# A change to a kernel

A Trainium2 kernel in Tile. Each change is traced through the code before it is run; then its result is given, and at the end why.

## The inputs

From the reference program:

~~~python
D_MODEL = 1024
BATCH = 1
SEQ = 256
DEPTH = 2
N_A_LAYERS = DEPTH // 2
N_B_LAYERS = DEPTH - N_A_LAYERS
LRU_WIDTH = D_MODEL
LRU_HEADS = 8
LRU_BLOCK = LRU_WIDTH // LRU_HEADS
CONV_WIDTH = 4
LRU_C = 8.0
HEAD_DIM = 64
N_HEADS = D_MODEL // HEAD_DIM
N_KV_GROUPS = 4
HEADS_PER_GROUP = N_HEADS // N_KV_GROUPS
CMP_BLOCK = 32
CMP_STRIDE = 16
CMP_HIDDEN = 256
SLC_BLOCK = 64
SLC_TOPK = 16
N_LOCAL_BLOCKS = 2
WINDOW = 512
Q_BLOCK = 128
ROPE_THETA = 10000.0
FFN_HIDDEN = ((8 * D_MODEL // 3 + 255) // 256) * 256
EPS = 1e-6
NEG = -1e30
FORCE = 1e30
kernel_name = "yoco_rglru_nsa_hybrid"
_drawn_inputs = setup_inputs
def setup_inputs(seed: int = 0) -> dict:
    key = jax.random.key(seed)
    ks = jax.random.split(key, 26)
    def nrm(k, shape, scale):
        return jax.random.normal(k, shape, jnp.float32) * scale
    def gain(k, shape):
        return 1.0 + 0.02 * jax.random.normal(k, shape, jnp.float32)
    R, NA, NB = LRU_WIDTH, N_A_LAYERS, N_B_LAYERS
    u = jax.random.uniform(ks[7], (NA, R), jnp.float32, minval=0.9, maxval=0.999)
    s = u ** (1.0 / LRU_C)
    a_lambda = jnp.log(s) - jnp.log1p(-s)
    nq = N_HEADS * HEAD_DIM + 3 * N_HEADS
    return {
        "x": nrm(ks[0], (BATCH, SEQ, D_MODEL), 1.0),
        "a_norm": gain(ks[1], (NA, D_MODEL)),
        "a_w_in": nrm(ks[2], (NA, D_MODEL, 2 * R), D_MODEL ** -0.5),
        "a_conv_w": nrm(ks[3], (NA, CONV_WIDTH, R), CONV_WIDTH ** -0.5),
        "a_conv_b": nrm(ks[4], (NA, R), 0.01),
        "a_gate_w": nrm(ks[5], (NA, 2, LRU_HEADS, LRU_BLOCK, LRU_BLOCK), LRU_BLOCK ** -0.5),
        "a_gate_b": nrm(ks[6], (NA, 2, R), 0.01),
        "a_lambda": a_lambda,
        "a_w_out": nrm(ks[8], (NA, R, D_MODEL), R ** -0.5),
        "kv_norm": gain(ks[9], (D_MODEL,)),
        "kv_w": nrm(ks[10], (D_MODEL, 6 * N_KV_GROUPS * HEAD_DIM), D_MODEL ** -0.5),
        "k_norm": gain(ks[11], (3, HEAD_DIM)),
        "cmp_pos": nrm(ks[12], (2, CMP_BLOCK, HEAD_DIM), 0.02),
        "cmp_w1": nrm(ks[13], (2, CMP_BLOCK * HEAD_DIM, CMP_HIDDEN), (CMP_BLOCK * HEAD_DIM) ** -0.5),
        "cmp_b1": nrm(ks[14], (2, CMP_HIDDEN), 0.01),
        "cmp_w2": nrm(ks[15], (2, CMP_HIDDEN, HEAD_DIM), CMP_HIDDEN ** -0.5),
        "cmp_b2": nrm(ks[16], (2, HEAD_DIM), 0.01),
        "b_norm": gain(ks[17], (NB, D_MODEL)),
        "b_w_in": nrm(ks[18], (NB, D_MODEL, nq), D_MODEL ** -0.5),
        "b_gate_b": nrm(ks[19], (NB, 3 * N_HEADS), 0.01),
        "q_norm": gain(ks[20], (NB, HEAD_DIM)),
        "b_w_out": nrm(ks[21], (NB, N_HEADS * HEAD_DIM, D_MODEL), (N_HEADS * HEAD_DIM) ** -0.5),
        "f_norm": gain(ks[22], (DEPTH, D_MODEL)),
        "f_w_in": nrm(ks[23], (DEPTH, D_MODEL, 2 * FFN_HIDDEN), D_MODEL ** -0.5),
        "f_w_out": nrm(ks[24], (DEPTH, FFN_HIDDEN, D_MODEL), FFN_HIDDEN ** -0.5),
    }
def setup_inputs(seed=0):
    import zlib
    import numpy as np
    out = dict(_drawn_inputs(seed))
    spreads = {}
    factors = {'a_norm': 4.507,
     'a_gate_b': 8.0,
     'kv_norm': 8.0,
     'k_norm': 8.0,
     'cmp_pos': 27.107,
     'cmp_b1': 50.623,
     'cmp_b2': 30.491,
     'b_norm': 8.0,
     'b_gate_b': 60.504,
     'q_norm': 8.0,
     'f_norm': 2.819}
    for name, (base, spread) in spreads.items():
        noise = np.random.default_rng([zlib.crc32(name.encode()), seed]).standard_normal(out[name].shape)
        drawn = base * np.exp(spread * noise) if base else spread * noise
        out[name] = __import__('jax').numpy.asarray(drawn.astype(out[name].dtype))
    for name, factor in factors.items():
        out[name] = (out[name] * factor).astype(out[name].dtype)
    return out
~~~

## The kernel

This version passes the check below. Parts that the changes do not touch are left out, as marked.

~~~python
import math
import re
from contextlib import ExitStack
import numpy as np
import concourse.bass as bass
import concourse.tile as tile
from concourse import mybir
from concourse._compat import with_exitstack
F32 = mybir.dt.float32
F32R = mybir.dt.float32r
AF = mybir.ActivationFunctionType
ALU = mybir.AluOpType
AX = mybir.AxisListType
PSUM = bass.MemoryType.PSUM
P = 128
S = 256
D = 1024
KT = D // P
NT = S // P
HD = 64
NH = 16
G = 4
HG = 4
FH = 2816
FC = FH // 256
NCMP = 15
CSTRIDE = 16
CBLK = 32
EPS = 1e-6
NEG = -1e30
STREAM = (
    [1024] * 16 + [1024] * 8
    + [1024] * (6 * FC)
    + [1024] * 8 + [1072] * 8 + [1024] * 12 + [1024] * 8
    + [1024] * (6 * FC)
)
WT = 1072
KV0 = 24 + 6 * FC
Q0 = KV0 + 8
C0 = Q0 + 8
V0 = C0 + 4
# ... lines 42 to 49 stand in the diff
cp0 kp0 kc14 w99V kp0 w99 kc15 w100 kp0 ct011 ct000 ct011 kc16 kc17 ct000V kp0 w100 ct010 q00 ct010 kp0V kp1 w101V
kt00 kp1 q01 kt00 w101 kp1 q02 kt00 kp1 ct001 q03 cp1 ct001 ct101 ct100 w102V ct101 q10 w103 w102 kt01 w104 q11 w103
kp1 ct100 w104 q12 w105 bl0V q04 w105 q05 bl0V w106V bl0V q06 kt01V bl0 kp1V kt01 w106G bl0 q07 ct110 qp00 qg0 q13
qp01 qp00 bl0G ct110 qg0 q14 w107 qp01 q15 qp00 w107 qp00 qp01 w108 q16 qp00 qp01V w109 qg0 qp01 w108 q17 qp02 w109G
qp02 qt000 qp10 cm00a qt000 w110 qg1 qp10 qt010 cm01 qp02 qt010 qg1 w110 qr0 w111 ct111 s000t cm02 ct111 qg1 w111
qp02 w112 cm03 qp02 bl1V s000 s010m bl1 qp11 w112 qt011a s011t s000 bl1 v00 s010 bl1 qt011 v01 w113V qp10 bl1 qp11
qp10 v02 bl1G s010 qp10V kt10 cg0 s001 w113 qp12 qp11 cg0 v10 kt10 w114 s000 s001 s000 v11 cg0 s001 s011 w114G v12
s010 kt10 qp12 cg0 v03 w115 s010 s011 v13 cg0 vp0V w115G vp0 co0m s020 co0 vp1 w116V co0t qt021a w117 kt11a co0
qt021V qt100 s020 cm10t w116G qt100 kt11 s011 qp12V ck qt020m kt11 cm11 qp11 qp12V qt020 ck qp12 w117 s020 cm12 ck
s001 ck s001 cm13 vp1 qp11 ck s021m g ck cg1 ck qt120a s011 s020 cg1 s021 qt121a qt110 qt120 t000m qt121 qt111a cg1
s030t s021 qr1 t000V cs00a s030 cs03 cs01 t000 cg1 cs02 qt110 t010m cg1 cz0 t001m t010 s020 co1 s100 co1 cz0V s030
co1a co1 cz0 s021 s100 cz0 qt111 cv cz0 s030 t010 s031 s030 w118 cz0 t011m t001 cs10t s031 cz0 cs12 s100 cs11 t001
s021 cs13 cz0V cv s101 s100 cz0V s031 s100 t020a cv pt00m cz1 s110t s101 pt02a s102t pt00 t011 s110 pv00a s101 s031
t011 s031 s101 pt01m s102 t020 t021m s101 pt01 t030a t020 s102 s103m pt02V cz1 t031a pv00V t021 pv01a s102 s103 s110
s102 cz1 t021 s103 pt03 cz1 pv01V s111t s110 pv00 pv02 s110 pv00 pv01 cz1 s103 pv00 pt03 cz1 s103 t030 s112 s111
t031 pv02 cz1 t030 s111 t100 t101m t031 w118G t103a pv02 pv02 t102 pv01 cz1V t100 s111 pv03a pv01 t101 pv02 s112
w119 cz1 s113m t100 t102 s122 t101 t103 s111 pt10 s112 t102 s121m pv03V w119G s120t t103 pt10 s130 s113 pv10t s112
pv03 s113 pv03V s112 s120 w120 pv03 s113 s113V s120 o00 w120 pv10 t110m w121 t113 s121 o01 t110 w121G s120 s120V
s121 o02 t110 w122 s122 pt11m t112m pv10 pv10 w122G o03 pt11V t112 pv10 t113 t112 s123t s121 t113 t111m s121 s130
s131m t111 pt12 s122 o04 t111 pt12V s130 s123 pv11 s122 s131 s123 s122 s130 s131 s130 s123 s123V o10 pv11 s131 w123
pv11 s131 pv11V t120 pv11 t122 w123 t123m t122 s132m t120 t123V o11 w124 s132 o05 w124G t120 t122 t121 s133t t121V
s132 o12 t123 w125 s133 pt13m o13 s132 t121 w125G s133 pt13V pv12t s132V x1 s133 s133V w126 w127V t131m w127G pv12V
t132 pv12 pv12 t130m pv12 o06 t132V t130 t131 t130 w126G t133 t131 o07 t133 t132 t133 o14 on0 pv13 w128V on0 on0 on0
on0 o15 pv13 pv13 pv13 u pv13 u w128 u o16 u u o17 w129V u w129G on1 on1 on1 on1 on1
"""
def f32v(ap):
    return ap.bitcast(F32)
# ... lines 77 to 82 stand in the diff
        self.named = {"A": nc.scalar, "V": nc.vector, "G": nc.gpsimd}
        self.now = self.bank = ""
    def pick(self, default):
        return self.named.get(self.now, default)
    def copy(self, dst, src):
        if self.now == "V":
            self.nc.vector.tensor_copy(dst, src)
        else:
            self.nc.scalar.copy(dst, src)
    def scale(self, dst, src, col, default="A"):
        if (self.now or default) == "V":
            self.nc.vector.tensor_scalar(dst, src, col, None, ALU.mult)
        else:
            self.nc.scalar.activation(dst, src, AF.Copy, scale=col)
class Weights:
    def __init__(self, nc, on, pool, src, raws, parts):
        self.nc, self.on, self.pool, self.src = nc, on, pool, src
        self.bufs = raws, parts
        self.off = 0
        self.nload = 0
        self.raw = {}
        self.nsplit = 0
        self.parts = {}
        self.gain = {}
# ... lines 107 to 115 left out
    def pieces(self):
        nc = self.nc
        i = self.nsplit
        self.nsplit += 1
        w = STREAM[i]
        self.load(i + 1)
        t = self.raw.pop(i)
        h = self.pool.tile([P, WT], F32R, tag="wh", name=f"wh{i}", bufs=self.bufs[1])
        lo = self.pool.tile([P, WT], F32R, tag="wl", name=f"wl{i}", bufs=self.bufs[1])
        self.parts[i] = (h, lo)
        if i in self.gain:
            g = self.gain[i]
            n = g.shape[1]
            cs = [slice(k * w // n, (k + 1) * w // n) for k in range(n)]
            for k, c in enumerate(cs):
                self.on.scale(h[:, c], t[:, c], g[:, k:k + 1])
            yield
            for k, c in enumerate(cs):
                nc.vector.scalar_tensor_tensor(lo[:, c], t[:, c], g[:, k:k + 1], f32v(h[:, c]),
                                               ALU.mult, ALU.subtract)
        else:
            self.on.copy(h[:, :w], t[:, :w])
            yield
            self.on.pick(nc.gpsimd if i in LOW_ON_POOL else nc.vector).tensor_tensor(lo[:, :w], t[:, :w], f32v(h[:, :w]), ALU.subtract)
        self.load(i + 1 + self.bufs[0])
    def split(self, upto):
        while self.nsplit < min(upto, len(STREAM)):
            run(self.pieces())
    def get(self, i):
        self.split(i + 1)
        return self.parts[i]
@with_exitstack
def hybrid_trunk(ctx: ExitStack, tc: tile.TileContext, x, wsrc, gatew, gains, vecs, cvec, hvec, rope_c, rope_cc,
                 masks, sel, posT, w2d, out):
    nc = tc.nc
    V, A, T, GP = nc.vector, nc.scalar, nc.tensor, nc.gpsimd
# ... lines 152 to 154 left out
    const = ctx.enter_context(tc.tile_pool(name="const", bufs=1))
    wpool = ctx.enter_context(tc.tile_pool(name="wpool", bufs=1))
    psum = ctx.enter_context(tc.tile_pool(name="psum", bufs=1, space=PSUM))
    work = ctx.enter_context(tc.tile_pool(name="work", bufs=1))
    on = Engines(nc)
    def bank(tag, name):
        tag = {"m": "mm", "a": "acc", "t": "tp"}.get(on.bank, tag)
        return psum.tile([P, 512], F32, tag=tag, name=name, bufs={"mm": 2, "acc": 4, "tp": 2}[tag])
    def gain(i):
        g = work.tile([P, D], F32, tag="gain", name=f"gain{i}", bufs=1)
        nc.sync.dma_start(g, gains[i:i + 1, :].broadcast_to([P, D]))
        return g[:, 0:512], g[:, 512:1024]
    W = Weights(nc, on, wpool, wsrc, 4, 6)
    warm = const.tile([P, 1], F32, name="warm")
    V.memset(warm, 0.0)
    A.activation(warm, warm, AF.Exp)
    zero = const.tile([P, P], F32, name="zero")
    GP.memset(zero, 0.0)
    grow = work.tile([P, D], F32, tag="gain", name="grow", bufs=1)
    V.memset(grow, 0.0)
    GP.memset(zero[0:1, :], 1.0)
    hres = [const.tile([P, D], F32, name=f"hres{t}") for t in range(NT)]
    for t in range(NT):
        for i in range(2):
            c = slice(i * 512, (i + 1) * 512)
# ... lines 180 to 182 left out
    msk = const.tile([P, 128 + 32 + 2], F32, name="msk")
    nc.sync.dma_start(msk, masks[:, 0:162])
    vec = const.tile([P, 80], F32, name="vec")
    nc.sync.dma_start(vec, vecs)
    W.load(3)
    wps = bank("mm", "warmps").rearrange("p (a b) -> p a b", b=P)[:, 0:2]
    def warm_up(n):
        for _ in range(n):
            T.matmul(wps, zero, zero[:, None, :].to_broadcast([P, 2, P]), start=True, stop=True)
    warm_up(WARM[0])
    g0 = [bank("acc", f"g0{i}") for i in range(2)]
    for i in range(2):
        T.matmul(g0[i], zero, grow[:, i * 512:(i + 1) * 512], start=True, stop=True)
    warm_up(WARM[1])
    ident = msk[:, 0:128]
    mcmp = msk[:, 128:160].rearrange("p (t c) -> p t c", t=NT)
    vcmp = msk[:, 160:162]
    mhalf = const.tile([P, 16], F32, name="mhalf")
    GP.memset(mhalf, -0.5)
    for i in range(8):
        W.gain[KV0 + i] = vec[:, 64 + i:65 + i]
# ... lines 204 to 209 stand in the diff
        return [work.tile([P, KT, S], F32R, tag=f"u{c}", name=f"u{c}{nm}", bufs=2) for c in "hl"]
    def acc_pair(nm):
        return [bank("acc", f"acc{nm}_{n}") for n in range(2)]
    def residual(t, ps):
        for n in range(2):
            c = slice(n * 512, (n + 1) * 512)
            V.tensor_tensor(hres[t][:, c], hres[t][:, c], ps[n], ALU.add)
    xns = {}
    def norm_rows(t, g, nm):
        ss = work.tile([P, 4], F32, tag="ss", name=f"ss{nm}", bufs=4)
        xn = work.tile([P, D], F32, tag="xn", name=f"xn{nm}", bufs=2)
        xns[nm] = xn
        for i in range(2):
            c = slice(i * 512, (i + 1) * 512)
            A.activation(xn[:, c], hres[t][:, c], AF.Square, scale=1.0 / 32.0, accum_out=ss[:, i:i + 1])
        yield
        V.tensor_scalar(ss[:, 2:3], ss[:, 0:1], ss[:, 1:2], EPS, ALU.add, ALU.add)
        yield
        GP.tensor_tensor(ss[:, 3:4], ss[:, 2:3], mhalf[:, 0:1], ALU.pow)
        yield
        rs = ss[:, 3:4]
        for i in range(2):
            c = slice(i * 512, (i + 1) * 512)
            if g is None:
                on.scale(xn[:, c], hres[t][:, c], rs, "V")
            else:
                V.scalar_tensor_tensor(xn[:, c], hres[t][:, c], rs, g[i], ALU.mult, ALU.mult)
    def norm_tr(t, u, nm, tag="tp"):
        xn = xns.pop(nm)
        pts = [bank(tag, f"ntp{nm}_{i}") for i in range(2)]
        for i in range(2):
            for j in range(4):
                T.transpose(pts[i][:, j * P:(j + 1) * P], xn[:, (4 * i + j) * P:(4 * i + j + 1) * P], ident)
            yield
        for i in range(2):
            pv = pts[i].rearrange("p (k q) -> p k q", k=4)
            uh, ul = (m[:, 4 * i:4 * i + 4, t * P:(t + 1) * P] for m in u)
            on.copy(uh, pv)
            yield
            V.tensor_tensor(ul, pv, f32v(uh), ALU.subtract)
            yield
    def mm3(ps, ah, al, bh, bl, start, stop):
        T.matmul(ps, ah, bh, start=start, stop=False)
        T.matmul(ps, ah, bl, start=False, stop=False)
        T.matmul(ps, al, bh, start=False, stop=stop)
    ap = ExitStack()
    pa = ap.enter_context(tc.tile_pool(name="pa", bufs=1))
    f = "p k s -> p (k s)"
    uah, ual = u_tiles("a")
    hb = pa.tile([P, 16], F32, name="hb")
    sp = pa.tile([P, 8, 8], F32, name="sp")
    euler = pa.tile([P, 8], F32, name="euler")
    gw = pa.tile([P, 16, P], F32, name="gw")
    X = pa.tile([P, KT, S], F32, name="X")
    TI = pa.tile([P, KT, S], F32, name="TI")
    AA = pa.tile([P, KT, S], F32, name="AA")
    TH = pa.tile([P, KT, S], F32, name="TH")
    yh = pa.tile([P, KT, S], F32R, name="yh")
    yl = pa.tile([P, KT, S], F32R, name="yl")
    GP.memset(euler, math.exp(-1.0))
    nc.sync.dma_start(gw.rearrange("p k j -> p (k j)"), gatew)
    W.load(4)
    lam = vec[:, 56:64]
    ab, e, z, z2, acc, r0, c2, nc2 = (sp[:, i, :] for i in range(8))
    def decay():
        V.tensor_scalar(z, e, 2.0, None, ALU.add)
        yield
        V.reciprocal(r0, z)
        yield
        V.tensor_tensor(z, e, r0, ALU.mult)
        yield
        V.tensor_tensor(z2, z, z, ALU.mult)
        yield
        V.tensor_scalar(acc, z2, 1.0 / 17.0, None, ALU.mult)
        yield
        for k in (15, 13, 11, 9, 7, 5, 3):
            V.scalar_tensor_tensor(acc, acc, 1.0 / k, z2, ALU.add, ALU.mult)
            yield
        V.scalar_tensor_tensor(acc, acc, 1.0, z, ALU.add, ALU.mult)
        yield
        V.tensor_scalar(r0, lam, -1.0, 0.0, ALU.mult, ALU.max)
        yield
        V.scalar_tensor_tensor(acc, acc, 2.0, r0, ALU.mult, ALU.add)
        yield
        V.tensor_scalar(c2, acc, 2.0, None, ALU.mult)
# ... lines 295 to 416 stand in the diff
        fp = ExitStack()
        pf = fp.enter_context(tc.tile_pool(name=f"pf{layer}", bufs=1))
        acc = [None, None]
        hid, hT = {}, {}
        end = wi + 6 * FC
        def in_base(c):
            return wi if c == 0 else wi + 4 + 6 * (c - 1)
        def out_base(c):
            return in_base(c + 1) + 4 if c < FC - 1 else end - 2
        def in_mm(t, c, late=None):
            ps = bank("mm", f"f{layer}i{t}_{c}")
            for k in range(KT):
                if late and k == KT - 1:
                    late()
                h, lo = W.get(in_base(c) + k // 2)
                s = slice((k % 2) * 512, (k % 2 + 1) * 512)
                mm3(ps, tok(u[0], k, t), tok(u[1], k, t), h[:, s], lo[:, s], k == 0, k == KT - 1)
            return ps
        def act(t, c, ps):
            th = pf.tile([P, 256], F32, tag="fth", name=f"fth{layer}_{t}_{c}", bufs=2)
            A.activation(th, ps[:, 0:256], AF.Silu)
            hd = pf.tile([P, 256], F32, tag="fhid", name=f"fhid{layer}_{t}_{c}", bufs=2)
            V.tensor_tensor(hd, th, ps[:, 256:512], ALU.mult)
            hid[t, c] = hd
        def parts(c):
            return [pf.tile([P, 2, S], F32R, tag=f"fh{x}", name=f"fh{x}{layer}_{c}", bufs=2) for x in "hl"]
        def tr(t, c):
            pt = bank("tp", f"f{layer}t{t}_{c}")[:, :256]
            hd = hid.pop((t, c))
            for k in range(2):
                T.transpose(pt[:, k * P:(k + 1) * P], hd[:, k * P:(k + 1) * P], ident)
            if c not in hT:
                hT[c] = parts(c)
            hh, hl = (tok(m, slice(0, 2), t) for m in hT[c])
            pv = pt.rearrange("p (k q) -> p k q", k=2)
            A.copy(hh, pv)
            V.tensor_tensor(hl, pv, f32v(hh), ALU.subtract)
        def in_fm(c, between=()):
            tag = "mm" if c % 2 else "tp"
            ps = [bank(tag, f"f{layer}{x}_{c}").rearrange("p (k s) -> p k s", k=2) for x in "gu"]
            for j in range(4):
                h, lo = W.get(in_base(c) + j)
                for k in range(KT):
                    s = slice(k * P, (k + 1) * P)
                    mm3(ps[j // 2][:, j % 2], h[:, s], lo[:, s], u[0][:, k], u[1][:, k], k == 0, k == KT - 1)
# ... lines 462 to 464 left out
        def act_fm(c, ps):
            hT[c] = parts(c)
            ths = []
            for q in range(2):
                th = pf.tile([P, S], F32, tag="fth", name=f"gth{layer}_{c}{q}", bufs=2)
                A.activation(th, ps[0][:, q], AF.Silu)
                ths.append(th)
            for q, th in enumerate(ths):
                hd = pf.tile([P, S], F32, tag="fhid", name=f"ghd{layer}_{c}{q}", bufs=2)
                V.tensor_tensor(hd, th, ps[1][:, q], ALU.mult)
                A.copy(hT[c][0][:, q], hd)
                V.tensor_tensor(hT[c][1][:, q], hd, f32v(hT[c][0][:, q]), ALU.subtract)
        def out_mm(t, c):
            hh, hl = hT[c]
            last = c == FC - 1
            for banks in ((0,), (1,)) if last else ((0, 1),):
                for k in range(2):
                    h, lo = W.get(out_base(c) + k)
                    for n in banks:
                        s = slice(n * 512, (n + 1) * 512)
                        mm3(acc[t][n], tok(hh, k, t), tok(hl, k, t), h[:, s], lo[:, s], False, last and k == 1)
                if last:
                    fin(t, acc[t], banks[0])
        def out_both(c):
            if c == 0:
                for t in range(NT):
                    acc[t] = acc_pair(f"f{layer}_{t}")
            hh, hl = hT.pop(c)
            for k in range(2):
                h, lo = W.get(out_base(c) + k)
                for t in range(NT):
                    for n in range(2):
                        s = slice(n * 512, (n + 1) * 512)
                        mm3(acc[t][n], tok(hh, k, t), tok(hl, k, t), h[:, s], lo[:, s], c == 0 and k == 0, False)
        with tc.manual_schedule():
            ps = in_mm(0, 0, mid)
            act(0, 0, ps)
            W.split(wi + 6)
            ps = in_mm(1, 0)
            act(1, 0, ps)
        for c in range(1, FC - 1):
            W.split(in_base(c) + 4)
            ps = in_fm(c, [lambda: tr(0, 0), lambda: tr(1, 0)] if c == 1 else ())
# ... lines 508 to 512 left out
        W.split(end)
        ps = in_fm(c)
        act_fm(c, ps)
        for t in range(NT):
# ... lines 517 to 521 left out
    pt1 = bp.enter_context(tc.tile_pool(name="pt1", bufs=1))
# ... lines 523 to 529 left out
    w2 = pt1.tile([P, 2, 2, HD], F32, name="w2")
    ktab = p1.tile([P, NT, 2, 2, HD], F32, name="ktab")
    qtab = p1.tile([P, NT, 2, HD], F32, name="qtab")
# ... lines 533 to 535 left out
    def tables():
        tab = work.tile([P, D], F32, tag="gain", name="tab", bufs=1)
# ... lines 538 to 540 left out
        for dst, src in ((hv, hvec[:, 0:nhv].broadcast_to([P, nhv])), (bgate, hvec[:, nhv:nhv + 48].broadcast_to([P, 48])),
# ... lines 542 to 544 left out
                         (w2.rearrange("p c k d -> p (c k d)"), w2d), (neg, masks[:, 162:418])):
            nc.sync.dma_start(dst, src)
        gl = [hv[:, i * HD:(i + 1) * HD] for i in range(8)]
        rp = rp.rearrange("p (t c d) -> p t c d", t=NT, c=2)
        rpc = rpc.rearrange("p (c d) -> p c d", c=2)
        GP.tensor_scalar(hv[:, 6 * HD:8 * HD], hv[:, 6 * HD:8 * HD], HD ** -0.5, None, ALU.mult)
        for t in range(NT):
            for c in range(2):
                for br in range(2):
                    GP.tensor_tensor(ktab[:, t, c, br, :], rp[:, t, c, :], gl[1 + br + 3 * c], ALU.mult)
                GP.tensor_tensor(qtab[:, t, c, :], rp[:, t, c, :], gl[6 + c], ALU.mult)
        for c in range(2):
            GP.tensor_tensor(ctab[:, c, :], rpc[:, c, :], gl[3 * c][:60], ALU.mult)
        GP.tensor_copy(identr, ident)
        GP.tensor_copy(negr, neg)
    ukv = u_tiles("kv")
    ps = {}
# ... lines 562 to 577 left out
    def pool2():
        if not opened:
            b1p.close()
            opened.append(bp.enter_context(tc.tile_pool(name="p2", bufs=1, reuse_waits="tile")))
        return opened[0]
    def head_rms(src, st, scr, n, parts=P):
        A.activation(scr, src, AF.Square, scale=1.0 / 8.0)
# ... lines 585 to 590 left out
    def proj_n(base, cols, ps, t, k):
        h, lo = W.parts[base + k]
        for p, (c0, c1) in zip(ps, cols):
# ... lines 594 to 604 left out
    def v_mm(t, i):
        if i == 0:
            ps["v", t] = bank("acc", f"v{t}")
        h, lo = W.parts[V0 + i]
# ... lines 609 to 680 left out
        A.activation(xn, pv, AF.Square, scale=1.0 / 8.0)
# ... lines 682 to 702 left out
        A.activation(gt, gt, AF.Tanh, scale=0.5)
# ... lines 704 to 736 left out
    def cm_mm(kv, i):
        if i == 0:
            ps["cm", kv] = bank("mm", f"cm{kv}")[:60, :256]
        h, lo = W.parts[(C0, C1)[kv] + i]
# ... lines 741 to 749 left out
        A.activation(h2, hx, AF.Square, scale=math.sqrt(0.044715))
# ... lines 751 to 753 left out
        A.activation(h2, h3, AF.Tanh, scale=math.sqrt(2.0 / math.pi))
# ... lines 755 to 758 left out
    def cmp_out(kv):
# ... lines 760 to 767 left out
        po = bank("mm", f"co{kv}")[:60, :HD]
# ... lines 769 to 806 left out
    def cmp_scores(t, g):
# ... lines 808 to 810 left out
        for h in range(g * HG, g * HG + HG):
            T.matmul(o[:, h], qT[t][:, h, :], kch[:, g], start=True, stop=True)
        yield
    def cmp_soft(t):
# ... lines 815 to 821 left out
        e = on.pick(GP)
        e.tensor_tensor(s, s, s2, ALU.add)
        e.tensor_tensor(s, s, mcmp[:, t, None, :].to_broadcast([P, NH, 16]), ALU.add)
        yield
        V.tensor_reduce(st[:, 0, :], s, AX.X, ALU.max)
        yield
        on.pick(GP).tensor_tensor(s, s, st[:, 0, :, None].to_broadcast([P, NH, 16]), ALU.subtract)
        yield
        A.activation(s, s, AF.Exp)
        yield
        V.tensor_reduce(st[:, 0, :], s, AX.X, ALU.add)
        V.reciprocal(st[:, 1, :], st[:, 0, :])
        yield
        e = on.pick(GP)
# ... lines 836 to 840 left out
        on.copy(pc[:, :, :, 0, :], both)
        yield
        on.pick(GP).tensor_tensor(pc[:, :, :, 1, :], both, f32v(pc[:, :, :, 0, :]), ALU.subtract)
        pcs[t] = pc.rearrange("p h a b c -> p h (a b) c")
        yield
    def cmp_tr(t, g):
        pt = bank("tp", f"pct{t}{g}")[:64]
        for i in range(HG):
            T.transpose(pt.bitcast(F32R)[:, i * P:(i + 1) * P], pcs[t][:, g * HG + i].rearrange("p a c -> p (a c)"), identr)
        yield
        pct[t, g] = pool2().tile([64, 512], F32R, tag="pct", name=f"pcT{t}{g}", bufs=2)
        on.copy(pct[t, g], pt)
        yield
    def scores(t, g, b):
# ... lines 855 to 860 left out
        hs = slice(h0, h0 + per)
        p = bank("acc", f"s{t}{g}{b}")
        for i in range(per):
            o = p[:, i * w:(i + 1) * w]
            q = qT[t][:, g * HG + h0 + i, :]
            T.matmul(o, q, kh[:, g, 0:nk].rearrange("p k b s -> p (k b s)"), start=True, stop=False)
            T.matmul(o, q, kl[:, g, 0:nk].rearrange("p k b s -> p (k b s)"), start=False, stop=False)
            T.matmul(o[:, w - 256:w], identr, negr, start=False, stop=True)
# ... lines 869 to 873 left out
        if nk == 1:
            V.tensor_reduce(sm[:, 0, hs, :], p.rearrange("p (h b s) -> p h b s", h=per, b=2), AX.X, ALU.max, negate=True)
# ... lines 876 to 882 left out
        for i in range(per):
            sv = p[:, i * w:(i + 1) * w].rearrange("p (k b s) -> p b k s", k=nk, b=2)
            for br in range(2):
                A.activation(pr[:, h1 + i, br], sv[:, br], AF.Exp, bias=sm[:, 0, h0 + i, br:br + 1],
                             scale=r[:, i:i + 1], accum_out=sm[:, 1, h0 + i, br:br + 1])
# ... lines 888 to 890 left out
        e = on.pick(GP)
# ... lines 892 to 896 left out
    def tr_p(t, g, i):
        nk = t + 1
        pt = bank("tp", f"ptp{t}{g}{i}")
        for h in range(HG):
            T.transpose(pt[:, h * P:(h + 1) * P], pp[t, g, h // (4 // nk)][:, h % (4 // nk), i % 2, i // 2, :], ident)
# ... lines 902 to 904 left out
        th, tl = ptt[t, g, i // 2]
        on.copy(th[:, i % 2], pt)
        yield
        V.tensor_tensor(tl[:, i % 2], pt, f32v(th[:, i % 2]), ALU.subtract)
        yield
    def pv_mm(t, g):
        po = bank("mm", f"pv{t}{g}")[:64]
        for i in range(2 * (t + 1)):
            th, tl = ptt[t, g, i // 2]
            mm3(po, vh[:, i // 2, i % 2, g, :], vl[:, i // 2, i % 2, g, :], th[:, i % 2], tl[:, i % 2], i == 0, False)
        T.matmul(po, vst[:, g, :], pct[t, g], start=False, stop=True)
        yield
        if not oT:
            oT.extend(u_tiles("o"))
        ov = po.rearrange("p (j e q) -> p e j q", j=2, e=2)
        k = slice(2 * g, 2 * g + 2)
        q = slice(t * P, (t + 1) * P)
        for e in range(2):
            o = slice(e * 64, (e + 1) * 64)
            on.copy(oT[0][o, k, q], ov[:, e])
# ... lines 925 to 927 left out
    def o_mm(t, k):
        if k == 0:
            ps["o", t] = acc_pair(f"f1o{t}")
        proj_k(t, BO0, oT[0], oT[1], ps["o", t], k)
        yield
    def h_norm(t):
        residual(t, ps["f", t])
        yield
        yield from norm_rows(t, None, f"kv{t}")
        yield
    def o_norm(t):
        residual(t, ps["o", t])
        yield
        yield from norm_rows(t, vals["g"], f"f1{t}")
        yield
    def act_table(i):
        A.activation(warm, warm, (AF.Exp, AF.Silu)[i])
        yield
    def u_tr():
        vals["u1"] = u_tiles("f1")
        yield from norm_tr(0, vals["u1"], "f10")
    def load_gain():
        vals["g"] = gain(4)
        yield
    do = {
        "nt": lambda t: norm_tr(t, ukv, f"kv{t}"), "kc": kc_mm, "kp": post_k, "cp": post_c, "kt": tr_k, "ct": tr_c,
        "q": q_mm, "qp": q_post, "qt": tr_q, "qr": q_rms, "qg": q_gate, "bl": blocks, "cm": cm_mm, "cg": cmp_gelu, "co": cmp_out,
        "ck": cmp_k, "cv": cmp_v, "v": v_mm, "vp": post_v, "s": scores, "cs": cmp_scores, "cz": cmp_soft, "pt": cmp_tr,
# ... lines 956 to 972 stand in the diff
        for i in range(2):
            b = slice(i * 256, (i + 1) * 256)
            c = slice(n * 512 + i * 256, n * 512 + (i + 1) * 256)
            V.tensor_tensor(hres[t][:, c], hres[t][:, c], ps[n][:, b], ALU.add)
            nc.sync.dma_start(out[t * P:(t + 1) * P, c], hres[t][:, c])
    ffn(1, u1, F10, lambda: run(norm_tr(1, u1, "f11")), fin_f1)
def rope_tables(pos):
    half = HD // 2
    f = np.power(np.float32(10000.0), -np.arange(half, dtype=np.float32) / np.float32(half)).astype(np.float32)
    ang = (pos.astype(np.float32)[:, None] * f[None, :]).astype(np.float32).astype(np.float64)
    c, s = np.cos(ang), np.sin(ang)
    return np.stack([np.concatenate([c, c], 1), np.concatenate([-s, s], 1)], 1).astype(np.float32)
def shape_consts():
    q = np.arange(P)
    ident = np.eye(P, dtype=np.float32)
    neg = np.where(q[None, :] <= q[:, None], np.float32(0), np.float32(NEG)).astype(np.float32)
    tok = np.arange(S)
    last = np.arange(NCMP) * CSTRIDE + CBLK - 1
    mc = np.full((S, 16), NEG, np.float32)
    mc[:, :NCMP][last[None, :] <= tok[:, None]] = 0.0
    valid = (tok >= last[0]).astype(np.float32)
    masks = np.concatenate([ident, mc[:P], mc[P:], valid[:P, None], valid[P:, None], neg, neg], 1)
    rc = rope_tables(tok).reshape(NT, P, 2 * HD).transpose(1, 0, 2).reshape(P, NT * 2 * HD)
# ... lines 996 to 1003 left out
def pack(i):
    a_in, a_out = i["a_w_in"][0], i["a_w_out"][0]
    parts = []
    def rows(w, n):
        for k in range(0, w.shape[0] // P, n):
            parts.append(w[k * P:(k + n) * P].reshape(n, P, -1).transpose(1, 0, 2).reshape(-1))
    def a_tiles(c0):
        for j in range(8):
            w = a_in[:, c0 + j * P:c0 + (j + 1) * P]
            parts.append(w.reshape(KT, P, P).transpose(1, 0, 2).reshape(-1))
# ... lines 1014 to 1016 left out
    def f_tiles(layer):
        wi, wo = i["f_w_in"][layer], i["f_w_out"][layer]
        def w_in(c):
            if c:
                for a in (0, FH):
                    for j in range(2):
                        f0 = a + c * 256 + j * P
                        parts.append(wi[:, f0:f0 + P].reshape(KT, P, P).transpose(1, 0, 2).reshape(-1))
# ... lines 1025 to 1046 left out
    return {
        "x": i["x"].reshape(S, D),
        "wsrc": np.concatenate(parts),
        "gatew": i["a_gate_w"][0].transpose(2, 1, 0, 3).reshape(P, 16 * P),
        "gains": np.stack([i["a_norm"][0], i["f_norm"][0], i["kv_norm"], i["b_norm"][0], i["f_norm"][1]]),
        "vecs": vecs.reshape(10, KT, P).transpose(2, 0, 1).reshape(P, 80),
# ... lines 1053 to 1060 left out
def kernel(**inputs):
    import concourse.bacc as _bacc
    from concourse.bass_utils import run_bass_kernel_spmd as _run
# ... lines 1064 to 1066 left out
    for name in _ARGS:
        a = np.ascontiguousarray(arrs[name])
        arrays[f"in_{name}_dram"] = a
        args.append(nc.dram_tensor(f"in_{name}_dram", a.shape, mybir.dt.from_np(a.dtype), kind="ExternalInput").ap())
    out = nc.dram_tensor("out_0_dram", (S, D), F32, kind="ExternalOutput").ap()
# ... lines 1072 to 1074 left out
    return r.results[0]["out_0_dram"].reshape(1, S, D)
~~~

## The check

Each version is built for the chip and then run in the instruction-level simulator with its race detector on. The run must end, and the outputs must be finite and agree with the reference within bounds. A version can fail by a data race, a semaphore race, a deadlock, NaN or inf, wrong values, a read of memory that it has not written, or a refusal by the build. The simulator fills memory that was never written with NaN and refuses most reads of bytes that still belong to an earlier tile. Tile gives a tile its slot at its first write; tiles of one tag take their slots in the order in which the code first writes them, while other ready work may be reordered; a deadlock over slots is found when the kernel is built.

## Change 1, to the kernel above

~~~diff
--- before.py
+++ after.py
@@ -42,8 +42,19 @@
 C1 = V0 + 4
 BO0 = C1 + 4
 F10 = BO0 + 8
-LOW_ON_POOL = {0, 2, 3, 5, 8, 11, 12, 13, 25, 27}
+LOW_ON_POOL = {25, 27}
 WARM = 3, 0
+PLAN_A = """
+na0 na1 na0 na1 na0 na1 na0 na1 e0 w0 w0G e0 nt0 nt0 nt0 nt0 nt0 nt1a nt1 nt1 nt1 nt1 w1 w1 w2 w2G z0 c0 d0 d0 d0 c0
+d0 d0 d0 c0 d0 d0 d0 c0 w3 w3G z1 c1 d0 d0 d0 c1 d0 d0 d0 c1 d0 d0 d0 c1 w4 w4 z2 g0 g0 g0 g1 g1 g1 c2 d0 d0 d0 c2 d0
+d0 d0 c2 d0 d0 d0 c2 w5 w5G z3 g2 g2 g2 c3 d0 d0 d0 c3 d0 d0 d0 c3 d0 d0 d0 c3 w6 w6 z4 g3 g3 g3 c4 d0 d0 d0 c4 d0 d0
+d0 c4 d0 d0 d0 c4 w7 w7 z5 g4 g4 g4 c5 d0 d0 d0 c5 d0 d0 d0 c5 d0 d0 d0 c5 l0 l1 w8 w8G z6 g5 g5 g5 c6 d0 d0 d0 c6 d0
+d0 d0 c6 d0 d0 d0 c6 w9 w9 z7 g6 g6 g6 c7 d0 d0 d0 c7 d0 d0 d0 c7 d0 d0 d0 c7 w10 w10 z8 g7 g7 g7 l2 l3 w11 w11G l0 l1
+l2 l3 l0 l1 l0 l1 l0 l1 w12 w12G l2 l3 l2 l3 l2 l3 z9 y0 y0V w13 w13G z10 y1 y1V y0 y0 w14 w14 z11 y2 y2V y1 y1 w15
+w15 z12 y3 y3V y2 y2 w16 w16 z13 y4 y4V y3 y3 w17 w17 z14 y5 y5V y4 y4 w18 w18 z15 y6 y6V y5 y5 w19 w19 y7 y7 y6 y6 y7
+y7 gf0 w20 w20 w21 w21 o00 o01 o02 o03 o04 o10 w22 w22 o05 o11 w23 w23 o06 o12 w24 w24 o07 r0 r0 r0 r0 r0 r0 o13 w25
+w25 o14 w26 w26 o15 w27 w27 o16 nf0 nf0 nf0 nf0 nf0 o17 r1 r1 r1 r1 r1 r1
+"""
 PLAN = """
 w90 hn0 w90 hn0 w91 hn0 hn0 hn0A w91 w92 nt0 hn1 nt0 nt0 nt0 nt0 hn1 nt0 kc00 w92 kc01 hn1 w93V hn1 hn1 kc02 w93 nt1
 nt1 w94V nt1 kc03 nt1 w94 kc10 nt1V kc04 w95V nt1 kc11 w95 kc12 w96V w97 w96 x0 kc05 w97 kc06 w98V kc07 w98 kc13 kp0
@@ -77,6 +88,15 @@
 def run(pieces):
     for _ in pieces:
         pass
+def play(plan, do, on):
+    active = {}
+    for step in plan.split():
+        m = re.fullmatch(r"([a-z]+)(\d*)([amt]?)([AVG]?)", step)
+        op, on.bank, on.now = m[1] + m[2], m[3], m[4]
+        if op not in active:
+            active[op] = do[m[1]](*map(int, m[2]))
+        next(active[op], None)
+    on.now = on.bank = ""
 class Engines:
     def __init__(self, nc):
         self.nc = nc
@@ -204,6 +224,8 @@
         W.gain[Q0 + i] = vec[:, 72 + i:73 + i]
     for i in range(4):
         W.gain[V0 + i] = vec[:, 64 + 2 * i:66 + 2 * i]
+    def num(*digits):
+        return int("".join(map(str, digits)))
     def tok(a, k, t):
         return a[:, k, t * P:(t + 1) * P]
     def u_tiles(nm):
@@ -295,122 +317,93 @@
         yield
         V.tensor_scalar(nc2, acc, -4.0, None, ALU.mult)
         yield
-    dec = decay()
-    def tick(n=1):
-        for _ in range(n):
-            next(dec, None)
-    na = [norm_rows(t, g0, f"a{t}") for t in range(NT)]
-    for _ in range(3):
-        next(na[0])
-        next(na[1])
-    run(na[0])
-    run(na[1])
-    GP.memset(zero[0:1, :], 0.0)
-    A.activation(ab, lam, AF.Abs)
-    A.activation(hb, vec[:, 40:56], AF.Copy, scale=0.5)
-    W.split(1)
-    GP.tensor_tensor(e, euler, ab, ALU.pow)
-    run(norm_tr(0, (uah, ual), "a0"))
-    run(norm_tr(1, (uah, ual), "a1", "acc"))
-    W.split(3)
-    def z_mm(i, tag):
-        ps = bank(tag, f"z{i}")[:, :S]
-        h, lo = W.get(i)
-        terms = [(h, uah), (lo, uah), (h, ual)]
-        for n, (w, u) in enumerate(terms):
+    def consts():
+        GP.memset(zero[0:1, :], 0.0)
+        A.activation(ab, lam, AF.Abs)
+        A.activation(hb, vec[:, 40:56], AF.Copy, scale=0.5)
+        yield
+        GP.tensor_tensor(e, euler, ab, ALU.pow)
+        yield
+    zs, tr, yg, po, u0, gf0 = {}, {}, {}, {}, [], []
+    def z_mm(*d):
+        i = num(*d)
+        zs[i] = bank(("mm", "tp")[i // 2 % 2] if i < 8 else "acc" if i < 12 else "mm" if i < 14 else "tp", f"z{i}")[:, :S]
+        h, lo = W.parts[i]
+        for n, (w, u) in enumerate([(h, uah), (lo, uah), (h, ual)]):
             for k in range(KT):
-                T.matmul(ps, w[:, k * P:(k + 1) * P], u[:, k, :], start=(n == 0 and k == 0), stop=(n == 2 and k == KT - 1))
-        return ps
-    def conv(j, ps):
-        xr = X[:, j, :]
+                T.matmul(zs[i], w[:, k * P:(k + 1) * P], u[:, k, :], start=(n == 0 and k == 0), stop=(n == 2 and k == KT - 1))
+        yield
+    def conv(j):
+        xr, ps = X[:, j, :], zs[j]
         V.tensor_scalar(xr, ps, vec[:, 24 + j:25 + j], vec[:, 32 + j:33 + j], ALU.mult, ALU.add)
+        yield
         for s in (1, 2, 3):
-            tick(3)
             V.scalar_tensor_tensor(xr[:, s:], ps[:, :S - s], vec[:, 8 * (3 - s) + j:8 * (3 - s) + j + 1],
                                    xr[:, s:], ALU.mult, ALU.add)
+            yield
     def gates(j):
         ps = bank("acc", f"gt{j}").rearrange("p (k s) -> p k s", k=2)
         for k in range(2):
             T.matmul(ps[:, k, :], gw[:, 2 * j + k, :], X[:, j, :], start=True, stop=True)
+        yield
         tr = pa.tile([P, S], F32, name=f"tr{j}", tag="tr", bufs=2)
         A.activation(tr, ps[:, 0, :], AF.Tanh, bias=hb[:, j:j + 1], scale=0.5)
         A.activation(TI[:, j, :], ps[:, 1, :], AF.Tanh, bias=hb[:, 8 + j:9 + j], scale=0.5)
+        yield
         A.activation(AA[:, j, :], tr, AF.Exp, bias=nc2[:, j:j + 1], scale=nc2[:, j:j + 1])
         A.activation(TH[:, j, :], tr, AF.Tanh, bias=c2[:, j:j + 1], scale=c2[:, j:j + 1])
-    def lru_pre(q):
-        s = slice(4 * q, 4 * q + 4)
-        xr, ti = X[:, s, :].rearrange(f), TI[:, s, :].rearrange(f)
+        yield
+    def lru(q):
+        s = slice(2 * q, 2 * q + 2)
+        a, th, xr, ti = (m[:, s, :].rearrange(f) for m in (AA, TH, X, TI))
         V.scalar_tensor_tensor(xr, ti, 1.0, xr, ALU.add, ALU.mult)
-    def lru_sqrt():
-        for q in range(2):
-            th = TH[:, 4 * q:4 * q + 4, :].rearrange(f)
-            A.activation(th, th, AF.Sqrt, scale=0.25)
-    def lru_scan(q):
-        s = slice(4 * q, 4 * q + 4)
-        a, th, xr = (m[:, s, :].rearrange(f) for m in (AA, TH, X))
+        yield
+        A.activation(th, th, AF.Sqrt, scale=0.25)
+        yield
         V.scalar_tensor_tensor(th, a, 1.0, th, ALU.add, ALU.mult)
+        yield
         V.tensor_tensor(xr, xr, th, ALU.mult)
+        yield
         V.memset(AA[:, s, 0:1], 0.0)
-        V.tensor_tensor_scan(TI[:, s, :].rearrange(f), a, xr, 0.0, ALU.mult, ALU.add)
-    for j in range(8):
-        ps = z_mm(j, ("mm", "tp")[j // 2 % 2])
-        for k in ((), (), (0, 1))[j] if j < 3 else (j - 1,):
-            gates(k)
-        conv(j, ps)
-        if j == 5:
-            lru_pre(0)
-        W.split(j + 4)
-    def y_gelu(j):
+        V.tensor_tensor_scan(ti, a, xr, 0.0, ALU.mult, ALU.add)
+        yield
+    def y_out(j):
         yg = pa.tile([P, S], F32, name=f"yg{j}", tag="yg", bufs=4)
-        A.activation(yg, zy[j], AF.Gelu_apprx_tanh)
-        GP.tensor_tensor(yg, yg, TI[:, j, :], ALU.mult)
-        return yg
-    def y_split(j, yg):
-        A.copy(yh[:, j, :], yg)
+        A.activation(yg, zs[8 + j], AF.Gelu_apprx_tanh)
+        yield
+        on.pick(V).tensor_tensor(yg, yg, TI[:, j, :], ALU.mult)
+        yield
+        on.copy(yh[:, j, :], yg)
+        yield
         V.tensor_tensor(yl[:, j, :], yg, f32v(yh[:, j, :]), ALU.subtract)
-    zy, yg = {}, {}
-    for j in range(8):
-        zy[j] = z_mm(8 + j, "acc" if j < 4 else "mm" if j < 6 else "tp")
-        if j == 0:
-            gates(7)
-            lru_pre(1)
-            W.split(12)
-            lru_sqrt()
-            lru_scan(0)
-            W.split(13)
-            lru_scan(1)
-        if j >= 1:
-            yg[j - 1] = y_gelu(j - 1)
-            if j >= 2:
-                y_split(j - 2, yg[j - 2])
-            W.split(13 + j)
-    yg[7] = y_gelu(7)
-    y_split(6, yg[6])
-    y_split(7, yg[7])
+        yield
     def proj_k(t, base, ah, al, ps, k):
-        h, lo = W.get(base + k)
+        h, lo = W.parts[base + k]
         for n in range(2):
             c = slice(n * 512, (n + 1) * 512)
             mm3(ps[n], tok(ah, k, t), tok(al, k, t), h[:, c], lo[:, c], k == 0, k == KT - 1)
-    def project(base, ah, al, nm, u, gf, steps):
-        ps = [None, None]
-        for t, k in steps:
-            if k == 0:
-                ps[t] = acc_pair(f"{nm}o{t}")
-            proj_k(t, base, ah, al, ps[t], k)
-            if k == KT - 1:
-                residual(t, ps[t])
-                run(norm_rows(t, gf, f"{nm}{t}"))
-            if (t, k) == (1, KT - 2):
-                run(norm_tr(0, u, f"{nm}0"))
-            if t == 1 and k < KT - 1:
-                W.split(base + min(k, KT - 3) + 7)
-    gf0 = gain(1)
-    W.split(22)
-    u0 = u_tiles("f0")
-    project(16, yh, yl, "f0", u0, gf0,
-            [(0, k) for k in range(5)] + [(1, 0), (0, 5), (1, 1), (0, 6), (1, 2), (0, 7)]
-            + [(1, k) for k in range(3, KT)])
+    def a_proj(t, k):
+        if k == 0:
+            po[t] = acc_pair(f"f0o{t}")
+        proj_k(t, 16, yh, yl, po[t], k)
+        yield
+    def a_res(t):
+        residual(t, po[t])
+        yield
+        yield from norm_rows(t, gf0[0], f"f0{t}")
+        yield
+    def a_tr(t):
+        yield from norm_tr(t, u0, "f00")
+    def a_gain():
+        gf0.append(gain(1))
+        u0.extend(u_tiles("f0"))
+        yield
+    do = {
+        "na": lambda t: norm_rows(t, g0, f"a{t}"), "nt": lambda t: norm_tr(t, (uah, ual), f"a{t}"), "e": lambda _: consts(),
+        "d": lambda _: decay(), "w": lambda *n: W.pieces(), "z": z_mm, "c": conv, "g": gates, "l": lru, "y": y_out,
+        "o": a_proj, "r": a_res, "nf": a_tr, "gf": lambda _: a_gain(),
+    }
+    play(PLAN_A, do, on)
     ap.close()
     order.close()
     def ffn(layer, u, wi, mid, fin, more=None):
@@ -956,17 +949,7 @@
         "t": tr_p, "pv": pv_mm, "o": o_mm, "hn": h_norm, "x": act_table, "on": o_norm, "u": u_tr, "g": load_gain, "w": lambda *n: W.pieces(),
     }
     with tc.manual_schedule():
-        active = {}
-        for step in PLAN.split():
-            m = re.fullmatch(r"([a-z]+)(\d*)([amt]?)([AVG]?)(\*?)", step)
-            op, on.bank, on.now = m[1] + m[2], m[3], m[4]
-            if op not in active:
-                active[op] = do[m[1]](*map(int, m[2]))
-            if m[5]:
-                run(active[op])
-            else:
-                next(active[op], None)
-        on.now = on.bank = ""
+        play(PLAN, do, on)
     u1 = vals["u1"]
     bp.close()
     def fin_f1(t, ps, n):
~~~

### Trace

1. The hunks, in order.
 - `LOW_ON_POOL` shrinks to {25, 27}, and a `PLAN_A` string is added.
 - `play` becomes a shared helper: it parses a token, sets `on.bank` and `on.now`, and takes one `next` of the named generator.
 - `num` is added.
 - The first layer (norm, transpose, z, conv, gates, lru, y, projection) becomes generators. They touch tiles `X`, `TI`, `AA`, `TH`, `yh`, `yl`, `uah`, `ual`, `u0`, PSUM tags mm, acc and tp, and weight tags `wh` and `wl`.
 - The `PLAN` loop becomes `play(PLAN, do, on)`, without the `*` suffix.

2. `LOW_ON_POOL`: does any low-half subtraction lose its engine? The removed members are 0, 2, 3, 5, 8, 11, 12, 13. `PLAN_A` has `w0G`, `w2G`, `w3G`, `w5G`, `w8G`, `w11G`, `w12G`, `w13G`, and `pick` returns GpSimd for G. Tokens `w25 w25` and `w27 w27` use the default, which is GpSimd for these. All operands are SBUF, and the same subtractions were on GpSimd before the change, so GpSimd is legal. The engine of each split is kept.

3. Weight order. `pieces()` takes `i = self.nsplit` at its first `next`, so tokens must come in order. They run w0, w1, w2, ..., w27, each exactly twice: one step for the high half, one for the low half and `load(i + 1 + self.bufs[0])`. Before, the last split was `base + min(k, KT - 3) + 7` = 16 + 5 + 7 = 28, so 0 to 27 were split. The count agrees, and `ffn` with `wi` = 24 goes on from 28. Each `z_mm` i uses `W.parts[i]` after w_i is complete (w0 before z0, w15 before z15). Projections `o00` to `o17` use 16 to 23; o05 follows w21, o06 follows w22 and o07 follows w24. All are present.

4. `play` in general: a generator advances by one yield per token, and nothing finishes a generator that runs short. The old code ended its norm and transpose sequences with `run(...)`. The removed lines include `run(na[0])`, `run(na[1])`, `run(norm_tr(0, (uah, ual), "a0"))`, `run(norm_tr(1, (uah, ual), "a1", "acc"))` and `run(norm_tr(0, u, f"{nm}0"))`. So each token count must cover each piece of work.

5. Norm: `norm_rows` has three yields and a final part that writes `xn`, so four nexts. `na0` and `na1` occur four times each. `xn` is complete for both before the transposes. `consts` has two work parts, and `e0` occurs twice; `e` and `hb` are written before `d0` and `g0`. These close.

6. Decay: the yields are 5 (z, r0, z, z2, acc) + 7 in the loop + 5 (acc, r0, acc, c2, nc2) = 17. c0 carries nine `d0` tokens and c1 nine more, 18 in all, before `g0`. So `c2` and `nc2` exist when `gates(0)` reads them.

7. Conv has four steps and `c0` to `c7` appear four times each. Gates have three steps, each three tokens. `g7 g7 g7` follows c7, and `l2 l3` start after g4, g5, g6 and g7. Lru has five steps: `l0` is 1 + 4 = 5 tokens, `l2` is 1 + 1 + 3 = 5. `y_out` has four steps: `y0 y0V`, then `y0 y0`; y7 is `y7 y7 y6 y6 y7 y7`, four. `a_res` needs five nexts (residual, then four of `norm_rows`), and has six. `gf0` precedes `r0`. Each of these closes on its count.

8. Transposes: does `norm_tr` get enough tokens? Its code, unchanged, is a loop of two with `T.transpose` four times and then `yield` (2 yields). A second loop of two follows: `on.copy(uh, pv)`, `yield`, `V.tensor_tensor(ul, pv, f32v(uh), ALU.subtract)`, `yield` (4 yields). The pieces are:
 - next 1: transposes of k = 0 to 3
 - next 2: transposes of k = 4 to 7
 - next 3: copy high, k = 0 to 3
 - next 4: low, k = 0 to 3
 - next 5: copy high, k = 4 to 7
 - next 6: low, k = 4 to 7

 Six nexts are needed. `PLAN_A` reads `e0 nt0 nt0 nt0 nt0 nt0 nt1a nt1 nt1 nt1 nt1 w1`: five for nt0 and five for nt1. As a cross-check, the passing `PLAN` has nt0 six times (`w92 nt0 hn1 nt0 nt0 nt0 nt0 hn1 nt0`) and `u` six times. So six is the working count, and no later `nt0` or `nt1` stands in `PLAN_A`.

9. Follow it. After the five tokens, `ual[:, 4:8, 0:128]` and `ual[:, 4:8, 128:256]` have no writer. `ual` comes from `u_tiles("a")`, tag `ul`, its first use, so those bytes belong to no earlier tile of the tag. The tile has its slot from the write to k = 0 to 3. `z_mm(0)` then walks `[(h, uah), (lo, uah), (h, ual)]` with k = 0 to 7, and `u[:, k, :]` in the third term at k = 4 reads `ual[:, 4, :]`. These bytes were never written, hence NaN-filled. The fault is in program text and independent of the schedule.

10. The same shortfall recurs in `nf0`, five tokens: `u0[1][:, 4:8, 0:128]` is also left unwritten and `in_mm(0, 0, mid)` reads it through `tok(u[1], k, t)`. That comes later than z0.

11. PSUM tags: `nt1a` sets the bank tag to acc at the first next, when both banks are made. `nt0` takes tp, two banks. z0, z1 take mm, z2, z3 tp, which alternate with two buffers. `conv` of z_j ends before tag reuse two tokens on (c0 complete before z2). Z8 to z11 use acc and are evacuated by `y_out`. Nothing here comes before step 9.

12. Forecast: the first fault met is z0's third term reading the never-written half of `ual`, certain on every schedule. Its symptom may be a NaN in `zs[0]`, but the cause is a read of unwritten memory. The expected class is therefore G, with E the near alternative.

Verdict before the run: it reads memory that it has not written, or goes out of bounds (chance of passing: 3 in 100).

### Result

The version read memory that it had not written, or went out of bounds.

~~~text
RuntimeError: Attempt to read data for sbuf tensor ula_110 (id: 18) accessed memory that's uninitialized
~~~

## Trying a fix

Steps 8 and 9 found it: the message's `ula_110` is `ual`, whose `[:, 4:8]` lows need the sixth `next` of `nt0` and `nt1`. Step 10's `nf0` has the same shortfall. `PLAN_A` must supply one more token for each, before its reader.

~~~diff
--- before.py
+++ after.py
@@ -46,5 +46,5 @@
 WARM = 3, 0
 PLAN_A = """
-na0 na1 na0 na1 na0 na1 na0 na1 e0 w0 w0G e0 nt0 nt0 nt0 nt0 nt0 nt1a nt1 nt1 nt1 nt1 w1 w1 w2 w2G z0 c0 d0 d0 d0 c0
+na0 na1 na0 na1 na0 na1 na0 na1 e0 w0 w0G e0 nt0 nt0 nt0 nt0 nt0 nt0 nt1a nt1 nt1 nt1 nt1 nt1 w1 w1 w2 w2G z0 c0 d0 d0 d0 c0
 d0 d0 d0 c0 d0 d0 d0 c0 w3 w3G z1 c1 d0 d0 d0 c1 d0 d0 d0 c1 d0 d0 d0 c1 w4 w4 z2 g0 g0 g0 g1 g1 g1 c2 d0 d0 d0 c2 d0
 d0 d0 c2 d0 d0 d0 c2 w5 w5G z3 g2 g2 g2 c3 d0 d0 d0 c3 d0 d0 d0 c3 d0 d0 d0 c3 w6 w6 z4 g3 g3 g3 c4 d0 d0 d0 c4 d0 d0
@@ -54,5 +54,5 @@
 w15 z12 y3 y3V y2 y2 w16 w16 z13 y4 y4V y3 y3 w17 w17 z14 y5 y5V y4 y4 w18 w18 z15 y6 y6V y5 y5 w19 w19 y7 y7 y6 y6 y7
 y7 gf0 w20 w20 w21 w21 o00 o01 o02 o03 o04 o10 w22 w22 o05 o11 w23 w23 o06 o12 w24 w24 o07 r0 r0 r0 r0 r0 r0 o13 w25
-w25 o14 w26 w26 o15 w27 w27 o16 nf0 nf0 nf0 nf0 nf0 o17 r1 r1 r1 r1 r1 r1
+w25 o14 w26 w26 o15 w27 w27 o16 nf0 nf0 nf0 nf0 nf0 nf0 o17 r1 r1 r1 r1 r1 r1
 """
 PLAN = """
~~~

Six tokens each let `nt0`, `nt1` and `nf0` reach their last subtraction, so both column halves of `ual`, and token block 0 of `u0[1]`, are written before any matmul reads them. No tile or bank is added. The other counts hold: 18 `d0` for 17 steps, 5 for each `l`, 4 for each `c` and `y`. The risk left is a fault hidden in left-out lines or in slot order; it looks small. Chance of passing: 93 in 100.

The patched version passed the check.

The run confirms that one more token for each of `nt0`, `nt1` and `nf0` is enough; the patched version was not run on a chip. The patch cures the fault: it emits the missing subtractions. It adds no wait beyond what they need, and gives up nothing of the change. The 18 `d0` named before the run are those ahead of `g0`; `PLAN_A` has 72, and those after the decay is done do nothing. No run tested the `nf0` token alone, so its need rests on the yield count, and its reader on a left-out `ffn` call.

## Why change 1 failed

The deciding rule comes from the code of `play`: a piece of a generator runs only if a token calls for it, and nothing drains one that runs short. Before the change, `run(...)` went through every piece of `norm_tr`, whatever its number of yields. A chip would be harmed too: the matmul would take whatever bytes lie there as the low half (not run).

The trace in hindsight. Steps 8 and 9 decided it.

Step 11 is false in "tag reuse two tokens on (c0 complete before z2)". z2 takes tp; the mm bank of z0 comes round again at z4, after `warmps`, z0 and z1. c0 is complete before z4 as well, so the conclusion stands.

The result settles step 12's doubt over the symptom: the read of `ual` itself was refused. Step 10's second shortfall, five `nf0` tokens, never showed in a run: the first run stopped at the read of `ual`, and the patched version has six. That step leaned on the left-out `ffn` call of the first layer for its reader.

To carry over. When straight-line calls become generators stepped one yield per plan token, with nothing to drain them, count the pieces of each generator (its yields, and one more where code follows the last yield, as in `norm_rows`) against its tokens in the plan, and follow the last piece to its first reader.
